# A change to a kernel

A Trainium2 kernel in Tile. Each change is traced through the code before it is run; then its result is given, and at the end why.

## The inputs

From the reference program:

~~~python
D_MODEL = 1024
BATCH = 1
SEQ = 256
DEPTH = 2
N_EVEN = (DEPTH + 1) // 2
N_ODD = DEPTH // 2
D_FF = 2816
EPS = 1e-6
ROPE_THETA = 500000.0
HEAD_DIM = 64
ROT_DIM = HEAD_DIM // 4
Q_BLOCK = 128
NEG = -1e30
BIG = 1e30
LRU_WIDTH = D_MODEL // 2
LRU_BLOCKS = 8
LRU_BLOCK_DIM = LRU_WIDTH // LRU_BLOCKS
CONV_WIDTH = 4
LRU_C = 8.0
MOBA_HEADS = (D_MODEL // 2) // HEAD_DIM
MOBA_WIDTH = MOBA_HEADS * HEAD_DIM
MOBA_BLOCK = 256
MOBA_TOPK = 3
IN0_WIDTH = 2 * LRU_WIDTH + 3 * MOBA_WIDTH
MIX0_WIDTH = LRU_WIDTH + MOBA_WIDTH
NSA_HEADS = D_MODEL // HEAD_DIM
NSA_KV_GROUPS = 2
NSA_HPG = NSA_HEADS // NSA_KV_GROUPS
CMP_LEN = 32
CMP_STRIDE = 16
SEL_BLOCK = 64
SEL_TOPK = 16
WINDOW = 512
CMP_HIDDEN = 128
NSA_QD = NSA_HEADS * HEAD_DIM
NSA_KVD = NSA_KV_GROUPS * HEAD_DIM
IN1_WIDTH = NSA_QD + 6 * NSA_KVD + 3 * NSA_HEADS
MIX1_WIDTH = NSA_QD
kernel_name = "hybrid_lru_moba_nsa_macaron_adaln"
_drawn_inputs = setup_inputs
def setup_inputs(seed: int = 0) -> dict:
    key = jax.random.key(seed)
    ks = jax.random.split(key, 24)
    f32 = jnp.float32
    D = D_MODEL
    def nrm(k, shape, s):
        return s * jax.random.normal(k, shape, f32)
    a8 = jax.random.uniform(ks[14], (N_EVEN, LRU_WIDTH), f32, 0.9, 0.999)
    sig = a8 ** (1.0 / LRU_C)
    return {
        "x": nrm(ks[0], (BATCH, SEQ, D), 1.0),
        "c": nrm(ks[1], (BATCH, D), 1.0),
        "mod_w": nrm(ks[2], (DEPTH, D, 9 * D), 0.5 * D ** -0.5),
        "mod_b": nrm(ks[3], (DEPTH, 9 * D), 0.02),
        "norm_g": 1.0 + nrm(ks[4], (DEPTH, 3, D), 0.05),
        "ffn_w1": nrm(ks[5], (DEPTH, 2, D, 2 * D_FF), D ** -0.5),
        "ffn_w2": nrm(ks[6], (DEPTH, 2, D_FF, D), D_FF ** -0.5),
        "mix0_in_w": nrm(ks[7], (N_EVEN, D, IN0_WIDTH), D ** -0.5),
        "lru_conv_w": nrm(ks[8], (N_EVEN, CONV_WIDTH, LRU_WIDTH), CONV_WIDTH ** -0.5),
        "lru_conv_b": nrm(ks[9], (N_EVEN, LRU_WIDTH), 0.02),
        "lru_wa": nrm(ks[10], (N_EVEN, LRU_BLOCKS, LRU_BLOCK_DIM, LRU_BLOCK_DIM), LRU_BLOCK_DIM ** -0.5),
        "lru_ba": nrm(ks[11], (N_EVEN, LRU_BLOCKS, LRU_BLOCK_DIM), 0.02),
        "lru_wx": nrm(ks[12], (N_EVEN, LRU_BLOCKS, LRU_BLOCK_DIM, LRU_BLOCK_DIM), LRU_BLOCK_DIM ** -0.5),
        "lru_bx": nrm(ks[13], (N_EVEN, LRU_BLOCKS, LRU_BLOCK_DIM), 0.02),
        "lru_lambda": jnp.log(sig) - jnp.log1p(-sig),
        "mix0_out_w": nrm(ks[15], (N_EVEN, MIX0_WIDTH, D), MIX0_WIDTH ** -0.5),
        "mix1_in_w": nrm(ks[16], (N_ODD, D, IN1_WIDTH), D ** -0.5),
        "cmp_pos": nrm(ks[17], (N_ODD, 2, CMP_LEN, HEAD_DIM), 0.1),
        "cmp_w1": nrm(ks[18], (N_ODD, 2, CMP_LEN * HEAD_DIM, CMP_HIDDEN), (CMP_LEN * HEAD_DIM) ** -0.5),
        "cmp_w2": nrm(ks[19], (N_ODD, 2, CMP_HIDDEN, HEAD_DIM), CMP_HIDDEN ** -0.5),
        "mix1_out_w": nrm(ks[20], (N_ODD, MIX1_WIDTH, D), MIX1_WIDTH ** -0.5),
        "final_norm_g": 1.0 + nrm(ks[21], (D,), 0.05),
    }
def setup_inputs(seed=0):
    import zlib
    import numpy as np
    out = dict(_drawn_inputs(seed))
    spreads = {}
    factors = {'norm_g': 2.819, 'lru_conv_b': 4.719, 'lru_ba': 8.0, 'lru_bx': 8.0, 'cmp_pos': 7.337}
    for name, (base, spread) in spreads.items():
        noise = np.random.default_rng([zlib.crc32(name.encode()), seed]).standard_normal(out[name].shape)
        drawn = base * np.exp(spread * noise) if base else spread * noise
        out[name] = __import__('jax').numpy.asarray(drawn.astype(out[name].dtype))
    for name, factor in factors.items():
        out[name] = (out[name] * factor).astype(out[name].dtype)
    return out
~~~

## The kernel

This version passes the check below. Parts that the changes do not touch are left out, as marked.

~~~python
from contextlib import ExitStack
import numpy as np
import concourse.bass as bass
import concourse.tile as tile
from concourse import mybir
from concourse._compat import with_exitstack
F32 = mybir.dt.float32
F32R = mybir.dt.float32r
BF16 = mybir.dt.bfloat16
ACTF = mybir.ActivationFunctionType
ALU = mybir.AluOpType
AX = mybir.AxisListType
P = 128
D = 1024
KD = 8
S = 256
# ... lines 17 to 22 left out
HEAD = 6
# ... lines 24 to 42 left out
class Stream:
# ... lines 44 to 51 left out
        self.split = {}
# ... lines 53 to 61 left out
    def step(self):
        nc = self.nc
        if self.ptr >= len(self.items):
            return False
        kind, i = self.items[self.ptr]
        raw = self.raw.pop(self.ptr)
        if kind == "w":
            pool, bufs = self.extra if i in range(SPL_BUFS, SPL_BUFS + XTRA) else (self.pool, SPL_BUFS)
            h = pool.tile([P, 1024], F32R, tag="wh", name="wh", bufs=bufs)
            l = pool.tile([P, 1024], F32R, tag="wl", name="wl", bufs=bufs)
            nc.scalar.activation(out=h, in_=raw, func=ACTF.Copy)
            n = 2 if i in self.halved else 1
            for o in range(0, 1024, 1024 // n):
                cols = slice(o, o + 1024 // n)
                nc.vector.tensor_tensor(out=l[:, cols], in0=raw[:, cols], in1=h.bitcast(F32)[:, cols],
                                        op=ALU.subtract)
            self.split[i] = (h, l)
        else:
            nc.vector.scalar_tensor_tensor(
                out=self.junk, in0=raw, scalar=1.0, in1=self.cond, op0=ALU.mult, op1=ALU.mult,
                accum_out=self.modraw[i // 8][:, i % 8:i % 8 + 1])
            self.done_m.add(i)
        self.ptr += 1
        self.issue()
        return True
    def need(self, i):
        while i not in self.split:
            assert self.step(), "stream blocked"
        return self.split[i]
    def need_m(self, i):
        while i not in self.done_m:
            assert self.step(), "stream blocked"
    def free(self, i):
        assert i == self.n_free
        del self.split[i]
        self.n_free += 1
@with_exitstack
def hybrid_trunk_kernel(ctx: ExitStack, tc: tile.TileContext, xT, c, wst, mst, prm_d, cst_d, wab_d, cw1_d, cw2_d,
                        out_d, n0, n1):
    nc = tc.nc
    V, A, PE, G = nc.vector, nc.scalar, nc.tensor, nc.gpsimd
    const = ctx.enter_context(tc.tile_pool(name="const", bufs=1))
# ... lines 104 to 110 stand in the diff
        banks4.close()
# ... lines 112 to 118 stand in the diff
        return psq["y"].tile([P, 512], F32, tag="y", name="y")
# ... lines 120 to 126 stand in the diff
        mm(out, a[0], b[0], start)
        mm(out, a[0], b[1], False)
        mm(out, a[1], b[0], False, stop)
    def move(out, in_):
        nc.sync.dma_start(out=out.bitcast(F32), in_=in_.bitcast(F32))
    def split(h, l, src):
        A.activation(out=h, in_=src, func=ACTF.Copy)
        V.tensor_tensor(out=l, in0=src, in1=h.bitcast(F32), op=ALU.subtract)
# ... lines 135 to 138 left out
    cond = const.tile([P, D], F32, name="cond")
    nc.sync.dma_start(out=cond[0:1], in_=c.partition_broadcast(1))
    x = const.tile([P, KD, S], F32, name="x")
# ... lines 142 to 152 left out
    HH = const.tile([P, KD, S + 2], F32R, name="HH")
    HL = const.tile([P, KD, S + 2], F32R, name="HL")
# ... lines 155 to 167 left out
    def preload(func, after):
        A.activation(out=dummy, in_=after, func=func, scale=0.0, bias=epst)
# ... lines 170 to 196 left out
    st = Stream(nc, wp, junk, cond, wst, mst, modraw, items, halved)
    nc.sync.dma_start(out=cst[:, 0:P], in_=cst_d[:, 0:P])
    st.issue()
    ident = C("ident")
    tri = C("tri")
# ... lines 202 to 207 left out
        V.tensor_scalar(out=mx, in0=lam, scalar1=-1.0, scalar2=0.0, op0=ALU.mult, op1=ALU.max)
        V.scalar_tensor_tensor(out=al, in0=lam, scalar=-1.0, in1=lam, op0=ALU.mult, op1=ALU.min)
        A.activation(out=y, in_=al, func=ACTF.Exp)
        V.tensor_scalar(out=z, in0=y, scalar1=2.0, scalar2=None, op0=ALU.add)
        V.reciprocal(out=z, in_=z)
        V.tensor_tensor(out=z, in0=z, in1=y, op=ALU.mult)
        V.tensor_tensor(out=z2, in0=z, in1=z, op=ALU.mult)
        V.tensor_scalar(out=po, in0=z2, scalar1=1.0 / 19.0, scalar2=1.0 / 17.0, op0=ALU.mult, op1=ALU.add)
# ... lines 216 to 218 left out
        V.tensor_tensor(out=po, in0=po, in1=z, op=ALU.mult)
        V.scalar_tensor_tensor(out=po, in0=po, scalar=2.0, in1=mx, op0=ALU.mult, op1=ALU.add)
        V.tensor_scalar(out=sp8, in0=po, scalar1=8.0, scalar2=None, op0=ALU.mult)
        V.tensor_scalar(out=nsp8, in0=po, scalar1=-8.0, scalar2=None, op0=ALU.mult)
    softplus()
    rows = [ps(), ps()]
# ... lines 225 to 227 left out
        A.activation(out=cond[:, o:o + D // 2], in_=rows[o // 512], func=ACTF.Silu)
# ... lines 229 to 236 left out
    def gain(l, i, k0=0, k1=KD):
# ... lines 238 to 294 left out
            rbs = tmp.tile([P, S], F32, tag="rbs", name="rbs", bufs=1)
            A.activation(out=rbs, in_=self.bank[:, S:2 * S], func=ACTF.Copy)
            return rbs
    def update(d, accs, gate):
        V.scalar_tensor_tensor(out=x[:, d], in0=accs[d // 2][:, d % 2 * S:d % 2 * S + S], scalar=gate[:, d:d + 1],
                               in1=x[:, d], op0=ALU.mult, op1=ALU.add)
    def transition(prev, amp, shift, p0, lag):
        steps, accs, gate, after = prev
# ... lines 303 to 306 left out
        banks = []
# ... lines 308 to 341 left out
        for _ in range(4):
# ... lines 343 to 351 left out
        rbs = sts.bcast()
# ... lines 353 to 357 left out
    def make_h(ks, rbs, amp, shift, hook=None):
        ts = {}
# ... lines 360 to 371 left out
    def ffn(name, l, i, prev):
        p0 = base[name]
# ... lines 374 to 377 left out
        accs = [None] * 4
# ... lines 379 to 403 left out
        if prev is None:
# ... lines 405 to 415 left out
            rbs = sts.bcast()
            amp = const.tile([P, 8], F32, name="amp00")
            shift = modv[0]
# ... lines 419 to 421 left out
            banks = [ps() for _ in range(4)] + [oa() for _ in range(HEAD - 4)]
            ready_q = 0
            for k in range(KD):
# ... lines 425 to 429 left out
                more = range(ready_q, min(2 * HEAD, 2 * k + 2))
# ... lines 431 to 448 left out
        else:
            amp, shift = params(l, i)
            parts = {}
            def load(j):
                ba, bb = banks[2 * j], banks[2 * j + 1]
# ... lines 454 to 456 left out
                V.tensor_tensor(out=ta, in0=ba[:, 0:S], in1=rbs, op=ALU.mult)
                A.activation(out=sab[:, 0:1], in_=ba[:, S:S + 1], func=ACTF.Copy)
                V.tensor_tensor(out=tb, in0=bb[:, 0:S], in1=rbs, op=ALU.mult)
                A.activation(out=sab[:, 1:2], in_=bb[:, S:S + 1], func=ACTF.Copy)
                s = pool.tile([P, S], F32, tag="s", name="s", bufs=2)
                A.activation(out=s, in_=ta, func=ACTF.Silu, bias=sab[:, 0:1])
                parts[j] = tb, sab, s
            def gated(j):
                tb, sab, s = parts.pop(j)
                g = pool.tile([P, S], F32, tag="g", name="g", bufs=2)
                V.scalar_tensor_tensor(out=g, in0=tb, scalar=sab[:, 1:2], in1=s, op0=ALU.add, op1=ALU.mult)
                gh = pool.tile([P, S], F32R, tag="gh", name="gh", bufs=HEAD)
                gl = pool.tile([P, S], F32R, tag="gl", name="gl", bufs=HEAD)
                A.activation(out=gh, in_=g, func=ACTF.Copy)
# ... lines 471 to 477 stand in the diff
                        preload(ACTF.Silu, rbs[:, 0:1])
                    if k == 4:
                        load(0)
                make_h(range(KD), rbs, amp, shift, hook)
                st.need(p0 + 6)
                load(1)
                st.need(p0 + 7)
                for f in [gated(j) for j in range(2)]:
                    f()
        for j in range(head, NFF):
            if prev is not None and j == head:
                bank = ob()
                for k in range(KD):
                    for half in range(2):
                        w1(j, half, k, bank)
                for h in "ab":
                    st.free(idx[h, j])
            else:
                bank = ps()
                for half in range(2):
                    for k in range(KD):
# ... lines 499 to 505 left out
            if j == NFF - 3:
                gate = gate_of(l, i)
                if (l, i) != (1, 2):
                    params(l + i // 2, (i + 1) % 3)
        def step(b):
            for d in (2 * b, 2 * b + 1):
                o_tile(NFF - 2, d)
                o_tile(NFF - 1, d)
            if b == 3:
                st.free(idx["o", NFF - 2])
                st.free(idx["o", NFF - 1])
                fp.__exit__(None, None, None)
        return [lambda b=b: step(b) for b in range(4)], accs, gate, gs[NFF - 1][0][:, 0:1].bitcast(F32)
    def attention(jobs, ap, filler):
        n = len(jobs)
        state = {}
        def scores(t):
            if jobs[t]["scores"] is None:
                return
            for n, parts in enumerate(jobs[t]["scores"]()):
                nm = ap.tile([P, 2], F32, tag="nm", name="nm", bufs=4)
                p = ap.tile([P, 3 * P], F32, tag="p", name="p", bufs=4)
                for s, o, w, c in ((parts[0], 0, P, 0), (parts[1], P, 2 * P, 1)):
                    V.tensor_tensor_reduce(p[:, o:o + w], s, tri[:, 2 * P - w:2 * P], -1.0, 3.0e38,
                                           ALU.add, ALU.min, nm[:, c:c + 1])
                sm = ap.tile([P, 2], F32, tag="sm", name="sm", bufs=4)
                state[t + n] = (nm, p, sm)
        def exps(t):
            nm, p, sm = state[t]
            for o, w, c in ((0, P, 0), (P, 2 * P, 1)):
                A.activation(out=p[:, o:o + w], in_=p[:, o:o + w], func=ACTF.Exp, scale=-1.0, bias=nm[:, c:c + 1],
                             accum_out=sm[:, c:c + 1])
        def norm(t):
            nm, p, sm = state[t]
            V.reciprocal(out=sm, in_=sm)
            if jobs[t]["gate"] is not None:
                V.tensor_tensor(out=sm, in0=sm, in1=jobs[t]["gate"], op=ALU.mult)
            for o, w, c in ((0, P, 0), (P, 2 * P, 1)):
                V.tensor_scalar(out=p[:, o:o + w], in0=p[:, o:o + w], scalar1=sm[:, c:c + 1], scalar2=None,
                                op0=ALU.mult)
        def trans(t):
            nm, p, sm = state.pop(t)
            pt = ps()
            for b in range(3):
                PE.transpose(pt[:, b * P:(b + 1) * P], p[:, b * P:(b + 1) * P], ident)
            th = ap.tile([P, 3 * P], F32, tag="pt", name="pt", bufs=3)
            if n > 16 and t % 6 == 0:
                V.tensor_copy(out=th, in_=pt[:, 0:3 * P])
            else:
                A.activation(out=th, in_=pt[:, 0:3 * P], func=ACTF.Copy)
            state[t] = th
        def pv(t):
            th = state.pop(t)
            jb = jobs[t]
            y = jb["y"]()
            mm(y[:, 0:S], jb["v"](0), th[:, 0:2 * P], jb["first"])
            mm(y[:, P:S], jb["v"](1), th[:, 2 * P:3 * P], False, jb["last"])
            if jb["done"] is not None:
                jb["done"]()
        for t in range(n + 4):
            if 0 <= t - 1 < n:
                exps(t - 1)
            if 0 <= t - 2 < n:
                norm(t - 2)
            if 0 <= t - 4 < n:
                pv(t - 4)
            if 0 <= t - 3 < n:
                trans(t - 3)
# ... lines 574 to 581 stand in the diff
        V.tensor_tensor(out=t1, in0=z, in1=C("ropec"), op=ALU.mult)
        V.tensor_tensor(out=t2, in0=rp[:, 0:S], in1=C("ropes"), op=ALU.mult)
        V.tensor_tensor(out=t1, in0=t1, in1=t2, op=ALU.add)
        return t1
    def gather(z, q):
        for e in range(2):
            nc.sync.dma_start(out=z[64 * e:64 * e + 64], in_=q[64 * e:64 * e + 16].rearrange("p i t -> p (i t)"))
    def scatter(q, z):
        for e in range(2):
            nc.sync.dma_start(out=q[64 * e:64 * e + 16].rearrange("p i t -> p (i t)"), in_=z[64 * e:64 * e + 64])
    def proj(idx, out, between=()):
        w = st.need(idx)
        for k in range(KD):
            mm3(out, at(w, k), hk(k), k == 0, k == KD - 1)
            if k < len(between):
                between[k]()
        st.free(idx)
    def proj2(i0, i1, o0, o1):
        w = [st.need(i0), st.need(i1)]
        for k in range(KD):
# ... lines 602 to 605 left out
    class OutProj:
# ... lines 607 to 619 left out
        def ready(self, k, src):
            self.y[k] = [self.pool.tile([P, S], F32R, tag=t, name=t, bufs=self.bufs) for t in ("yh", "yl")]
            split(*self.y[k], src)
            self.todo += [(k, d) for d in range(KD)]
        def some(self, n):
            while n > 0 and self.todo and self.todo[0][0] != KD - 1:
                self.one(*self.todo.pop(0))
                n -= 1
        def step(self, b):
            if b == 0:
                self.some(100)
            for d in (2 * b, 2 * b + 1):
                self.one(KD - 1, d)
    def mixer0(prev):
        amp, shift = params(0, 1)
        p0 = base["m0"]
        with in_order():
            qb, rbs = transition(prev, amp, shift, p0, 3)
            make_h(range(KD), rbs, amp, shift)
            st.need(p0 + 6)
        mp_ = tc.tile_pool(name="m0", bufs=1)
        mp = mp_.__enter__()
        op = OutProj(p0 + 20, mp, 6)
        qf = [mp.tile([P, 4, S], F32, name=f"qf{w}") for w in range(2)]
        vp = mp.tile([P, 2, 4, 192], F32, name="vp")
        G.memset(vp[:, :, :, 64:128], 0.0)
        with tc.tile_pool(name="lru", bufs=1) as lp:
            wab = lp.tile([P, 4, 2, P], F32, name="wab")
            nc.sync.dma_start(out=wab, in_=wab_d)
            xc = lp.tile([P, 4, S], F32, name="xc")
            rg = lp.tile([P, 4, S], F32, name="rg")
            ig = lp.tile([P, 4, S], F32, name="ig")
            aa = lp.tile([P, 4, S], F32, name="aa")
            th = lp.tile([P, 4, S], F32, name="th")
            sb = lp.tile([P, 4], F32, name="sb")
            z = [lp.tile([P, S], F32, name=f"z{w}") for w in range(2)]
            side = []
            def drain(budget):
                while side and budget > 0:
                    cost, f = side.pop(0)
# ... lines 660 to 666 stand in the diff
            def q_done(t):
                V.tensor_scalar(out=qf[0][:, t], in0=aa[:, t], scalar1=sb[:, t:t + 1], scalar2=0.125, op0=ALU.add,
                                op1=ALU.mult)
                if t == 3:
                    gather(z[0], qf[0])
            def conv(t, src):
                w = PR("cw")[:, 4 * t:4 * t + 4]
                A.activation(out=xc[:, t], in_=src, func=ACTF.Identity, scale=w[:, 3:4], bias=PR("cb")[:, t:t + 1])
                for s in (1, 2, 3):
                    V.scalar_tensor_tensor(out=xc[:, t, s:S], in0=src[:, 0:S - s], scalar=w[:, 3 - s:4 - s],
                                           in1=xc[:, t, s:S], op0=ALU.mult, op1=ALU.add)
            def gates(t):
                b = ob()
                mm(b[:, 0:S], wab[:, t, 0], xc[:, t], True, True)
                mm(b[:, S:2 * S], wab[:, t, 1], xc[:, t], False, True)
                A.activation(out=rg[:, t], in_=b[:, 0:S], func=ACTF.Sigmoid, bias=PR("ba")[:, t:t + 1])
                A.activation(out=ig[:, t], in_=b[:, S:2 * S], func=ACTF.Sigmoid, bias=PR("bx")[:, t:t + 1])
            def decay(t):
                A.activation(out=aa[:, t], in_=rg[:, t], func=ACTF.Exp, scale=nsp8[:, t:t + 1])
                A.activation(out=th[:, t], in_=rg[:, t], func=ACTF.Tanh, scale=sp8[:, t:t + 1])
# ... lines 687 to 752 left out
        jobs = []
        cur = {}
        for hd in range(8):
            i, e = hd // 2, hd % 2
            rows = slice(64 * e, 64 * e + 64)
            def ytile(i=i, e=e):
                if e == 0:
                    cur[i] = ybank()
                return cur[i]
            def done(i=i):
                b = cur.pop(i)
                op.ready(4 + i, b[:, 0:S])
            def scores(i=i, rows=rows):
                s = ps()
                q, k = qf[0][rows, i], qf[1][rows, i]
                mm(s[:, 0:P], q[:, 0:P], k[:, 0:P], True, True)
                mm(s[:, P:3 * P], q[:, P:2 * P], k, False, True)
                return [(s[:, 0:P], s[:, P:3 * P])]
# ... lines 771 to 773 left out
        def filler(t):
            op.some(5 if t < 6 else 4)
        banks_for("att0", 3, 1)
        attention(jobs, ap, filler)
        gate = gate_of(0, 1)
        params(0, 2)
        def step(b):
            op.step(b)
            if b == 3:
                ap_.__exit__(None, None, None)
                mp_.__exit__(None, None, None)
                banks_for("psp", 4, 0)
        return [lambda b=b: step(b) for b in range(4)], op.accs, gate, op.y[KD - 1][0][:, 0:1].bitcast(F32)
    def mixer1(prev):
        amp, shift = params(1, 1)
        p0 = base["m1"]
        with in_order():
            banks, rbs = transition(prev, amp, shift, p0, 3)
            make_h(range(KD), rbs, amp, shift)
            st.need(p0 + 6)
# ... lines 794 to 804 stand in the diff
        vb4 = mp.tile([P, 4, P], F32, name="vb4")
        pc = [mp.tile([P, 2 * P], F32, name=f"pc{w}") for w in range(2)]
        cw2 = mp.tile([P, 2, P], F32, name="cw2")
# ... lines 808 to 821 stand in the diff
            m = cp.tile([P, 4, S], F32, name="m")
            sb = cp.tile([P, 4], F32, name="sb")
            kc = cp.tile([P, 2, S], F32, name="kc")
            b0, b1 = oa(), oa()
            proj2(p0 + 4, p0 + 5, b0[:, 0:S], b1[:, 0:S])
            for q in range(4):
                V.tensor_tensor(out=m[:, q], in0=banks[q][:, 0:S], in1=rbs, op=ALU.mult)
# ... lines 829 to 872 stand in the diff
                pos = PR("pos")[:, 16 * w:16 * w + 16]
                for half in range(2):
                    rows = slice(64 * half, 64 * half + 64)
                    for g in range(2):
                        a = (kc if g == half else kx)[rows, w]
                        src = bass.AP(tensor=a.tensor, offset=a.offset + half,
                                      ap=[list(a.ap[0]), [2, 16], [16, 15]])
# ... lines 880 to 926 stand in the diff
                            in1=cm.unsqueeze(2).to_broadcast([P, 2, 8, 16]), op=ALU.add)
            nmx = ap.tile([P, 16], F32, tag="cnm", name="cnm", bufs=2)
            V.tensor_reduce(out=nmx, in_=sc16, axis=AX.X, op=ALU.max)
            V.tensor_tensor(out=sc16, in0=sc16, in1=nmx.unsqueeze(2).to_broadcast([P, 16, 16]), op=ALU.subtract)
            A.activation(out=sc, in_=sc, func=ACTF.Exp)
            sm = ap.tile([P, 16], F32, tag="csm", name="csm", bufs=2)
            V.tensor_reduce(out=sm, in_=sc16, axis=AX.X, op=ALU.add)
            V.reciprocal(out=sm, in_=sm)
            for t in range(2):
                v = sm[:, 8 * t:8 * t + 8].rearrange("p (i g) -> p i g", g=2)
                gt = gts[:, t].rearrange("p (g i c) -> p i g c", g=2, c=3)[:, 4 * w:4 * w + 4, :, 0]
                V.tensor_tensor(out=v, in0=v, in1=gt, op=ALU.mult)
# ... lines 939 to 1036 stand in the diff
    r = ffn("f10", 1, 0, r)
    r = mixer1(r)
    steps, accs, gate, after = ffn("f11", 1, 2, r)
    sts = Stats()
    with in_order():
        raw = [wp.tile([P, D], F32, tag="raw", name="raw", bufs=RAW_BUFS) for _ in range(4)]
        xg = [raw[d // 4][:, d % 4 * S:d % 4 * S + S] for d in range(KD)]
        o = raw[2:]
        pt = {}
        def scaled(d):
            V.tensor_scalar(out=xg[d], in0=x[:, d], scalar1=PR("fg")[:, d:d + 1], scalar2=None, op0=ALU.mult)
        def turned(d):
            for t in range(2):
                if d % 4 == 0:
                    pt[t, d // 4] = ps()
                c = d % 4 * P
                PE.transpose(pt[t, d // 4][:, c:c + P], xg[d][:, t * P:(t + 1) * P], ident)
        preload(ACTF.Sqrt, after)
# ... lines 1055 to 1076 left out
        for t, h in ((0, 0), (0, 1), (1, 0), (1, 1)):
            cols = slice(512 * h, 512 * h + 512)
# ... lines 1079 to 1083 left out
def _cols(w):
    n = w.shape[1] // P
    return w.reshape(KD, P, n, P).transpose(2, 1, 0, 3).reshape(n, P, KD * P)
# ... lines 1087 to 1123 left out
def _layout(i):
    f = {k: np.asarray(v) for k, v in i.items()}
    m0 = f["mix0_in_w"][0]
    xw, gw, qw, kw, vw = np.split(m0, 5, axis=1)
    p_m0 = list(_cols(qw)) + list(_cols(xw)) + list(_cols(kw))
    p_m0 += list(vw.reshape(4, 2, P, 512).transpose(0, 2, 1, 3).reshape(4, P, 1024))
    p_m0 += list(_cols(gw)) + list(f["mix0_out_w"][0].reshape(KD, P, D))
    m1 = f["mix1_in_w"][0]
    q, kc, vc, ks, vs, kw, vw, gl = np.split(m1, [1024 + 128 * n for n in range(7)], axis=1)
    q = q.reshape(D, 2, 8, 64).transpose(0, 2, 1, 3).reshape(D, D)
    tok = np.concatenate([vs, vw, gl], axis=1).reshape(KD, P, 304)
    tp = np.zeros((3, P, 1024), np.float32)
    for n in range(3):
        t = tok[3 * n:3 * n + 3]
# ... lines 1138 to 1144 stand in the diff
    prm = np.zeros((P, NPRM), np.float32)
    def put(name, a):
        o, n = PRM[name]
        prm[:, o:o + n] = a.reshape(P, n)
    put("ng", _percol(f["norm_g"]))
    put("fg", _percol(f["final_norm_g"]))
    put("mb", _percol(f["mod_b"]))
    put("cw", f["lru_conv_w"][0].reshape(4, 4, P).transpose(2, 1, 0))
# ... lines 1153 to 1156 left out
    put("pos", f["cmp_pos"][0].reshape(2, 16, 2, 64).transpose(2, 3, 0, 1))
    wab = np.zeros((P, 4, 2, P), np.float32)
    for n, name in enumerate(("lru_wa", "lru_wx")):
# ... lines 1160 to 1162 left out
    cw1 = f["cmp_w1"][0].reshape(2, 16, P, P).transpose(2, 0, 1, 3)
    cw2 = np.concatenate([f["cmp_w2"][0]] * 2, axis=2).transpose(1, 0, 2)
# ... lines 1165 to 1171 left out
def kernel(**inputs):
# ... lines 1173 to 1176 left out
    args = [nc.dram_tensor(k, a.shape, mybir.dt.from_np(a.dtype), kind="ExternalInput").ap()
            for k, a in arrays.items()]
    args.append(nc.dram_tensor("out", (S, D), F32, kind="ExternalOutput").ap())
# ... lines 1180 to 1183 left out
~~~

## The check

Each version is built for the chip and then run in the instruction-level simulator with its race detector on. The run must end, and the outputs must be finite and agree with the reference within bounds. A version can fail by a data race, a semaphore race, a deadlock, NaN or inf, wrong values, a read of memory that it has not written, or a refusal by the build. The simulator fills memory that was never written with NaN and refuses most reads of bytes that still belong to an earlier tile. Tile gives a tile its slot at its first write; tiles of one tag take their slots in the order in which the code first writes them, while other ready work may be reordered; a deadlock over slots is found when the kernel is built.

## Change 1, to the kernel above

~~~diff
--- before.py
+++ after.py
@@ -104,7 +104,8 @@
     wp = ctx.enter_context(tc.tile_pool(name="wp", bufs=1))
     tmp = ctx.enter_context(tc.tile_pool(name="tmp", bufs=2))
     accp = ctx.enter_context(tc.tile_pool(name="accp", bufs=2, space=bass.MemoryType.PSUM))
-    banks4 = ExitStack()
+    upper, banks4 = ExitStack(), ExitStack()
+    ctx.callback(upper.close)
     ctx.callback(banks4.close)
     psq = {}
     def banks_for(name, n, n_y):
@@ -112,7 +113,19 @@
         psq["ps"] = banks4.enter_context(tc.tile_pool(name=name, bufs=n, space=bass.MemoryType.PSUM))
         if n_y:
             psq["y"] = banks4.enter_context(tc.tile_pool(name=name + "y", bufs=n_y, space=bass.MemoryType.PSUM))
-    banks_for("psp", 4, 0)
+    def banks_std():
+        banks4.close()
+        upper.close()
+        psq["ob"] = upper.enter_context(tc.tile_pool(name="accq", bufs=2, space=bass.MemoryType.PSUM))
+        banks_for("psp", 4, 0)
+    def banks_att():
+        banks4.close()
+        upper.close()
+        pool = banks4.enter_context(tc.tile_pool(name="att", bufs=1, space=bass.MemoryType.PSUM))
+        def bank(tag, n):
+            return pool.tile([P, n, 512] if n > 1 else [P, 512], F32, tag=tag, name=tag)
+        return bank
+    banks_std()
     def ps():
         return psq["ps"].tile([P, 512], F32, tag="ps", name="ps")
     def ybank():
@@ -120,7 +133,7 @@
     def oa():
         return accp.tile([P, 512], F32, tag="oa", name="oa")
     def ob():
-        return accp.tile([P, 512], F32, tag="ob", name="ob")
+        return psq["ob"].tile([P, 512], F32, tag="ob", name="ob")
     def mm(out, lhsT, rhs, start, stop=False):
         PE.matmul(out, lhsT, rhs, start=start, stop=stop, skip_group_check=True)
     def mm3(out, a, b, start, stop=False):
@@ -471,7 +484,7 @@
                 gs[j] = (gh, gl)
                 return lambda: V.tensor_tensor(out=gl, in0=g, in1=gh.bitcast(F32), op=ALU.subtract)
             with in_order():
-                banks, rbs = transition(prev, amp, shift, p0, 3 if i == 0 else 4)
+                banks, rbs = transition(prev, amp, shift, p0, 3 if i == 0 else 4 - 2 * l)
                 pool = fp.__enter__()
                 def hook(k):
                     if k == 2:
@@ -574,8 +587,7 @@
             if t < n:
                 scores(t)
             filler(t)
-    def rope(z, ap):
-        rp = ob()
+    def rope(z, ap, rp):
         mm(rp[:, 0:S], C("rot"), z, True, True)
         t1 = ap.tile([P, S], F32, tag="rp1", name="rp1", bufs=1)
         t2 = ap.tile([P, S], F32, tag="rp2", name="rp2", bufs=1)
@@ -660,7 +672,7 @@
                     f()
                     budget -= cost
             def unrope(w):
-                scatter(qf[w], rope(z[w], lp))
+                scatter(qf[w], rope(z[w], lp, ob()))
             def q_part(t):
                 V.tensor_tensor(out=aa[:, t], in0=qb[t][:, 0:S], in1=rbs, op=ALU.mult)
                 V.tensor_copy(out=sb[:, t:t + 1], in_=qb[t][:, S:S + 1])
@@ -794,11 +806,9 @@
         mp_ = tc.tile_pool(name="m1", bufs=1)
         mp = mp_.__enter__()
         qf = [mp.tile([P, 4, S], F32, name=f"nqf{w}") for w in range(2)]
+        qr = [mp.tile([P, 4, S], F32, name=f"nqr{w}") for w in range(2)]
         kf = mp.tile([P, 2, S], F32, name="kf")
-        kh = mp.tile([P, 2, 2, S], F32R, name="kh")
-        kl = mp.tile([P, 2, 2, S], F32R, name="kl")
-        vp = mp.tile([P, 2, 2, 192], F32, name="nvp")
-        G.memset(vp[:, :, :, 64:128], 0.0)
+        vp = mp.tile([P, 2, 2, P], F32, name="nvp")
         gts = mp.tile([P, 2, 48], F32, name="gts")
         kbd = mp.tile([P, 32], F32, name="kbd")
         G.memset(kbd, 0.0)
@@ -808,14 +818,22 @@
         zk = mp.tile([P, S], F32, name="zk")
         zq = [mp.tile([P, S], F32, name=f"zq{w}") for w in range(2)]
         hid = [mp.tile([P, 2, 16], F32, name=f"hid{w}") for w in range(2)]
+        identb = mp.tile([P, P], BF16, name="identb")
+        maskb = mp.tile([P, 2, P], BF16, name="maskb")
         for w in range(2):
             G.memset(hid[w], 0.0)
         G.memset(zk, 0.0)
         nc.sync.dma_start(out=cw2, in_=cw2_d)
         def do_q(i, b):
-            A.activation(out=qf[i // 4][:, i % 4], in_=b, func=ACTF.Copy, scale=0.125)
+            w = i // 4
+            A.activation(out=qf[w][:, i % 4], in_=b, func=ACTF.Copy, scale=-0.125)
             if i % 4 == 3:
-                gather(zq[i // 4], qf[i // 4])
+                gather(zq[w], qf[w])
+                for e in range(2):
+                    rows = slice(64 * e + 16, 64 * e + 64)
+                    nc.sync.dma_start(out=qr[w][rows], in_=qf[w][rows])
+        def rope_q(w, pool, bank):
+            scatter(qr[w], rope(zq[w], pool, bank))
         with tc.tile_pool(name="cmp", bufs=1) as cp:
             cw1 = cp.tile([P, 2, 16, P], F32, name="cw1")
             nc.sync.dma_start(out=cw1, in_=cw1_d)
@@ -829,44 +847,24 @@
                 V.tensor_copy(out=sb[:, q:q + 1], in_=banks[q][:, S:S + 1])
                 A.activation(out=kc[:, q] if q < 2 else kf[:, q - 2], in_=m[:, q], func=ACTF.Identity,
                              bias=sb[:, q:q + 1])
-            kx = cp.tile([P, 2, S], F32, name="kx")
-            for g in range(2):
-                nc.sync.dma_start(out=kx[64 - 64 * g:128 - 64 * g], in_=kc[64 * g:64 * g + 64])
             for w in range(2):
                 for g in range(2):
                     r = 64 * g + w
                     nc.sync.dma_start(out=zk[r:r + 61:4], in_=kf[64 * g:64 * g + 16, w])
+            kx = cp.tile([P, 2, S], F32, name="kx")
+            for g in range(2):
+                nc.sync.dma_start(out=kx[64 - 64 * g:128 - 64 * g], in_=kc[64 * g:64 * g + 64])
             do_q(0, b0[:, 0:S])
             do_q(1, b1[:, 0:S])
-            vb = [ps(), ps()]
-            for q in range(3):
-                wh, wl = st.need(p0 + 6 + q)
-                for k in range(3 * q, min(3 * q + 3, KD)):
-                    sl = slice((k - 3 * q) * 304, (k - 3 * q) * 304 + 304)
-                    for t in range(2):
-                        ts = slice(t * P, (t + 1) * P)
-                        o = vb[t][:, 0:304]
-                        mm(o, HH[:, k, ts], wh[:, sl], k == 0)
-                        mm(o, HH[:, k, ts], wl[:, sl], False)
-                        mm(o, HL[:, k, ts], wh[:, sl], False, k == KD - 1)
-                st.free(p0 + 6 + q)
-            for t in range(2):
-                A.activation(out=gts[:, t], in_=vb[t][:, 256:304], func=ACTF.Sigmoid)
-                src = vb[t][:, 0:256].rearrange("p (a e d) -> p a e d", a=2, e=2)
-                dv = vp[:, t].rearrange("p a (b d) -> p a b d", b=3)[:, :, 0:3:2, :]
-                A.activation(out=dv, in_=src, func=ACTF.Copy)
-            preload(ACTF.Gelu_apprx_tanh, gts[:, 1, 0:1])
-            zr = rope(zk, cp)
+            zr = rope(zk, cp, ob())
             for w in range(2):
                 for g in range(2):
                     r = 64 * g + w
                     nc.sync.dma_start(out=kf[64 * g:64 * g + 16, w], in_=zr[r:r + 61:4])
-            for g in range(2):
-                a, b = slice(64 * g, 64 * g + 64), slice(64 - 64 * g, 128 - 64 * g)
-                A.activation(out=kh[a, g], in_=kf[a], func=ACTF.Copy)
-                A.activation(out=kh[b, g], in_=kf[a], func=ACTF.Copy)
-                V.tensor_tensor(out=kl[a, g], in0=kf[a], in1=kh[a, g].bitcast(F32), op=ALU.subtract)
-                V.tensor_tensor(out=kl[b, g], in0=kf[a], in1=kh[a, g].bitcast(F32), op=ALU.subtract)
+            for i in (2, 3):
+                b = oa()
+                proj(p0 + 4 + i, b[:, 0:S])
+                do_q(i, b[:, 0:S])
             x2 = []
             for w in range(2):
                 t = cp.tile([P, 16, 2, 15], F32, name=f"x2{w}")
@@ -880,47 +878,50 @@
                         V.tensor_tensor(out=t[rows, :, g, :], in0=src,
                                         in1=pos[rows].unsqueeze(2).to_broadcast([64, 16, 15]), op=ALU.add)
                 x2.append(t)
+            A.activation(out=identb, in_=ident, func=ACTF.Copy)
+            A.activation(out=maskb, in_=tri[:, P:2 * P].unsqueeze(1).to_broadcast([P, 2, P]), func=ACTF.Copy,
+                         scale=-1.0)
             hb = [ps(), ps()]
             def hidden(w, q):
                 o = hb[w][:, 0:32].rearrange("p (g c) -> p g c", g=2)[:, :, 0:15]
                 for n in (2 * q, 2 * q + 1):
                     mm(o, cw1[:, w, n], x2[w][:, n], n == 0, n == 15)
+            vb = [ps(), ps()]
+            for q in range(3):
+                wh, wl = st.need(p0 + 8 + q)
+                for k in range(3 * q, min(3 * q + 3, KD)):
+                    sl = slice((k - 3 * q) * 304, (k - 3 * q) * 304 + 304)
+                    for t in range(2):
+                        ts = slice(t * P, (t + 1) * P)
+                        o = vb[t][:, 0:304]
+                        mm(o, HH[:, k, ts], wh[:, sl], k == 0)
+                        mm(o, HH[:, k, ts], wl[:, sl], False)
+                        mm(o, HL[:, k, ts], wh[:, sl], False, k == KD - 1)
+                    hidden(k // 4, 2 * (k % 4))
+                    hidden(k // 4, 2 * (k % 4) + 1)
+                st.free(p0 + 8 + q)
+                if q == 0:
+                    rope_q(0, cp, ob())
+            for t in range(2):
+                A.activation(out=gts[:, t], in_=vb[t][:, 256:304], func=ACTF.Sigmoid)
+                A.activation(out=vp[:, t].rearrange("p a d -> p (a d)"), in_=vb[t][:, 0:256], func=ACTF.Copy)
+            preload(ACTF.Gelu_apprx_tanh, gts[:, 1, 0:1])
             for w in range(2):
-                b = oa()
-                proj(p0 + 9 + w, b[:, 0:S], [lambda w=w, q=q: hidden(w, q) for q in range(8)])
-                do_q(2 + w, b[:, 0:S])
                 o = hb[w][:, 0:32].rearrange("p (g c) -> p g c", g=2)[:, :, 0:15]
                 A.activation(out=hid[w][:, :, 0:15], in_=o, func=ACTF.Gelu_apprx_tanh)
             preload(ACTF.Exp, hid[1][:, 0, 0:1])
         ap_ = tc.tile_pool(name="att1", bufs=2)
         ap = ap_.__enter__()
-        qs = [ap.tile([P, 2, 4, S], F32R, name=f"qs{w}", bufs=1) for w in range(2)]
-        def stack_q(w, i0, i1):
-            for g in range(2):
-                a, b = slice(64 * g, 64 * g + 64), slice(64 - 64 * g, 128 - 64 * g)
-                src, hi = qf[w][a, i0:i1], qs[w][a, g, i0:i1]
-                A.activation(out=hi, in_=src, func=ACTF.Copy)
-                V.tensor_tensor(out=qs[w][b, g, i0:i1], in0=src, in1=hi.bitcast(F32), op=ALU.subtract)
-        def rope_q(w):
-            zr = rope(zq[w], ap)
-            zs = [ap.tile([P, S], F32R, tag=t, name=t, bufs=1) for t in ("zh", "zl")]
-            split(*zs, zr)
-            return zs
-        def place_q(w, zs):
-            for e in range(2):
-                for n in range(2):
-                    r = 64 * (e ^ n)
-                    move(qs[w][r:r + 16, e].rearrange("p i t -> p (i t)"), zs[n][64 * e:64 * e + 64])
         scb = {}
-        def cmp_scores(i):
+        def cmp_scores(i, bank=None):
             w = i // 4
-            if i % 4 == 0:
-                scb[w] = ob()
+            if bank is not None:
+                scb[w] = bank
             for t in range(2):
                 c = t * P + 32 * (i % 4)
                 mm(scb[w][:, c:c + 32], qf[w][:, i % 4, t * P:(t + 1) * P], kbd, i % 4 == 0 and t == 0, i % 4 == 3)
         def cmp_soft(w):
-            sc = ap.tile([P, 2, 8, 16], F32, tag="sc", name="sc", bufs=2)
+            sc = ap.tile([P, 2, 8, 16], F32, tag="sc", name="sc", bufs=1)
             sc16 = sc.rearrange("p t h c -> p (t h) c")
             cm = C("cmask").rearrange("p (t c) -> p t c", t=2)
             V.tensor_tensor(out=sc, in0=scb[w][:, 0:2 * P].rearrange("p (t h c) -> p t h c", t=2, h=8),
@@ -939,98 +940,169 @@
             V.tensor_scalar(out=sm[:, 0:8], in0=sm[:, 0:8], scalar1=C("valid")[:, 0:1], scalar2=None, op0=ALU.mult)
             V.tensor_tensor(out=sc16, in0=sc16, in1=sm.unsqueeze(2).to_broadcast([P, 16, 16]), op=ALU.mult)
             return sc
-        def cmp_trans(w, sc):
-            pt = ps()
+        def cmp_trans(w, sc, bank):
             scf = sc.rearrange("p t h c -> p (t h c)")
             for t in range(2):
-                PE.transpose(pt[:, t * P:t * P + P], scf[:, t * P:t * P + P], ident)
-            A.activation(out=pc[w], in_=pt[:, 0:2 * P], func=ACTF.Copy)
-        zs = rope_q(0)
-        stack_q(0, 0, 2)
-        stack_q(0, 2, 4)
-        place_q(0, zs)
-        b = oa()
-        proj(p0 + 11, b[:, 0:S])
-        do_q(4, b[:, 0:S])
+                PE.transpose(bank[:, t * P:t * P + P], scf[:, t * P:t * P + P], ident)
+            A.activation(out=pc[w], in_=bank[:, 0:2 * P], func=ACTF.Copy)
         bk = ps()
         mm(bk[:, 0:32], cw2[:, 0], hid[0].rearrange("p g c -> p (g c)"), True, True)
         for g in range(2):
             rows, cols = slice(64 * g, 64 * g + 64), slice(16 * g, 16 * g + 16)
-            A.activation(out=kbd[rows, cols], in_=bk[rows, cols], func=ACTF.Copy)
+            A.activation(out=kbd[rows, cols], in_=bk[rows, cols], func=ACTF.Copy, scale=-1.0)
         hid4 = ap.tile([P, 4, 32], F32, name="hid4", bufs=1)
         V.tensor_copy(out=hid4, in_=hid[1].rearrange("p g c -> p (g c)").unsqueeze(1).to_broadcast([P, 4, 32]))
-        b = oa()
-        proj(p0 + 12, b[:, 0:S])
-        do_q(5, b[:, 0:S])
-        for i in range(4):
+        cmp_scores(0, ob())
+        for i in range(1, 4):
             cmp_scores(i)
-        sc0 = cmp_soft(0)
         bv = ps()
         mm(bv[:, 0:P], hid4.rearrange("p a c -> p (a c)"), cw2[:, 1], True, True)
         V.tensor_tensor(out=vb4, in0=bv[:, 0:P].unsqueeze(1).to_broadcast([P, 4, P]),
                         in1=C("vsel").rearrange("p (a d) -> p a d", a=4), op=ALU.mult)
-        b = oa()
-        proj(p0 + 13, b[:, 0:S])
-        do_q(6, b[:, 0:S])
+        sc0 = cmp_soft(0)
+        att = banks_att()
         late = {}
-        def q7(k):
+        def q_step(i, k):
             if k == 0:
                 late["b"] = oa()
-                late["w"] = st.need(p0 + 14)
+                late["w"] = st.need(p0 + 7 + i)
+                st.need(p0 + 8 + i)
             b = late["b"][:, 0:S]
             mm3(b, at(late["w"], k), hk(k), k == 0, k == KD - 1)
             if k == KD - 1:
-                st.free(p0 + 14)
-                do_q(7, b)
+                st.free(p0 + 7 + i)
+                do_q(i, b)
         def soft1():
             late["sc"] = cmp_soft(1)
-        todo = [lambda k=k: q7(k) for k in range(KD)] + [lambda: cmp_trans(0, sc0)]
-        todo += [lambda i=i: cmp_scores(i) for i in range(4, 8)] + [lambda: None] * 6
-        todo += [lambda: late.update(z=rope_q(1)), lambda: stack_q(1, 0, 2), lambda: stack_q(1, 2, 4), lambda: place_q(1, late["z"]), soft1, lambda: None, lambda: None, lambda: cmp_trans(1, late["sc"])]
-        op = OutProj(p0 + 15, ap, 3)
-        jobs = []
-        cur = {}
-        for i in range(8):
+        def cmp1():
+            b = oa()
+            for i in range(4, 8):
+                cmp_scores(i, b if i == 4 else None)
+        y, accs = {}, [None] * 4
+        wo = p0 + 15
+        PIECES = [(0, 0), (1, 0), (0, 1), (1, 1), (2, 0), (2, 1), (3, 0), (3, 1)]
+        def out_step(b, k):
+            i = PIECES.index((b, k // 4))
+            w = st.need(wo + i)
+            if accs[b] is None:
+                accs[b] = oa() if b < 2 else ob()
+            for d in range(2):
+                c = k % 4 * 256 + d * P
+                mm3(accs[b][:, d * S:d * S + S], (w[0][:, c:c + P], w[1][:, c:c + P]), y[k], k == 0 and d == 0,
+                    k == KD - 1)
+            if k % 4 == 3:
+                st.free(wo + i)
+        todo = [(1, None, lambda i=i, k=k: q_step(i, k)) for i in range(4, 8) for k in range(KD)]
+        todo += [(1, None, lambda: rope_q(1, ap, oa())), (2, None, cmp1), (0, None, soft1)]
+        outs = [(2, k, lambda b=b, k=k: out_step(b, k)) for k0 in (0, 4) for k in range(k0, k0 + 4) for b in range(2)]
+        todo += [(1, None, lambda: cmp_trans(1, late["sc"], oa()))] + outs
+        def filler(n):
+            while todo and n > 0 and (todo[0][1] is None or todo[0][1] in y):
+                cost, _, f = todo.pop(0)
+                f()
+                n -= cost
+        def scores(u, t):
+            s = att("s%d" % t, 2)
+            q = qr[u // 4][:, u % 4, t * P:(t + 1) * P]
+            for g in range(2):
+                rows = slice(64 * g, 64 * g + 64)
+                o = s[:, g, 0:2 * P * (t + 1)].rearrange("p (b k) -> p b k", b=2)
+                if t == 0:
+                    mm(o, q[rows], kf[rows, :, 0:P], True)
+                else:
+                    mm(s[:, g], q[rows], kf[rows].rearrange("p b k -> p (b k)"), True)
+            for g in range(2):
+                o = s[:, g, 0:2 * P * (t + 1)].rearrange("p (b k) -> p b k", b=2)[:, :, t * P:(t + 1) * P]
+                mm(o, identb, maskb, False, True)
+            return s
+        units = [{} for _ in range(KD)]
+        def score(u, t):
+            s = units[u]["s", t] = scores(u, t)
+            nm = units[u]["nm", t] = ap.tile([P, 2, 2], F32, tag=f"nm{t}", name="nm", bufs=2)
+            V.tensor_reduce(out=nm, in_=s[:, :, 0:2 * P * (t + 1)].rearrange("p g (b k) -> p g b k", b=2), axis=AX.X,
+                            op=ALU.min)
+        def exps(u, t):
+            s, nm = units[u].pop(("s", t)), units[u].pop(("nm", t))
+            if t == 0:
+                units[u]["sm"] = ap.tile([P, 2, 2, 2], F32, tag="sm", name="sm", bufs=2)
+            n = P * (t + 1)
+            p = units[u]["p", t] = ap.tile([P, 4, n], F32, tag=f"p{t}", name="p", bufs=2)
             for g in range(2):
                 for br in range(2):
-                    first, last = g == 0 and br == 0, g == 1 and br == 1
-                    def ytile(i=i, first=first):
-                        if first:
-                            cur[i] = ybank()
-                        return cur[i]
-                    def done(i=i):
-                        b = cur.pop(i)
-                        mm(b[:, 0:S], vb4[:, i % 4], pc[i // 4], False, True)
-                        op.ready(i, b[:, 0:S])
-                    def scores(i=i, g=g):
-                        s0, s1 = ps(), ps()
-                        q = qs[i // 4][:, g, i % 4]
-                        for n, k in enumerate((kh, kl)):
-                            mm(s0[:, 0:2 * P].rearrange("p (b t) -> p b t", b=2), q[:, 0:P], k[:, g, :, 0:P],
-                               n == 0, n == 1)
-                            mm(s1, q[:, P:2 * P], k[:, g].rearrange("p b t -> p (b t)"), n == 0, n == 1)
-                        return [(s0[:, b * P:(b + 1) * P], s1[:, b * S:(b + 1) * S]) for b in range(2)]
-                    hd = 8 * g + i
-                    jobs.append(dict(scores=scores if br == 0 else None,
-                                     v=lambda kt, br=br, g=g: vp[:, kt, br, 64 * g:64 * g + P],
-                                     y=ytile, first=first, last=False, gate=gts[:, :, 3 * hd + 1 + br],
-                                     done=done if last else None))
-        def filler(t):
-            for _ in range(2):
-                if todo:
-                    todo.pop(0)()
-            op.some(1 if t < 30 else 4)
-        banks_for("att1", 3, 1)
-        attention(jobs, ap, filler)
+                    A.activation(out=p[:, 2 * g + br], in_=s[:, g, br * n:br * n + n], func=ACTF.Exp, scale=-1.0,
+                                 bias=nm[:, g, br:br + 1], accum_out=units[u]["sm"][:, t, g, br:br + 1])
+        def weights(u):
+            sm = units[u]["sm"]
+            V.reciprocal(out=sm, in_=sm)
+            for t in range(2):
+                gt = gts[:, t].rearrange("p (g i c) -> p g i c", g=2, c=3)[:, :, u, 1:3]
+                V.tensor_tensor(out=sm[:, t], in0=sm[:, t], in1=gt, op=ALU.mult)
+        def norm(u, t):
+            p, n = units[u]["p", t], P * (t + 1)
+            sm = units[u]["sm"][:, t].rearrange("p g b -> p (g b)")
+            V.tensor_tensor(out=p, in0=p, in1=sm.unsqueeze(2).to_broadcast([P, 4, n]), op=ALU.mult)
+        def turn(u, part):
+            if part == 0:
+                units[u]["th"] = ap.tile([P, 4, 3, P], F32, tag="th", name="th", bufs=1)
+            p = units[u]["p", min(part, 1)]
+            o = P if part == 2 else 0
+            pt = att("pt", 1)
+            for c in range(4):
+                PE.transpose(pt[:, c * P:(c + 1) * P], p[:, c, o:o + P], ident)
+            src = pt.rearrange("p (c t) -> p c t", c=4)
+            if part == 0:
+                A.activation(out=units[u]["th"][:, :, part], in_=src, func=ACTF.Copy)
+            else:
+                V.tensor_copy(out=units[u]["th"][:, :, part], in_=src)
+        def values(u):
+            th, b = units[u]["th"], att("y", 1)
+            mm(b[:, 0:S], vb4[:, u % 4], pc[u // 4], True)
+            for br in range(2):
+                for kt in range(2):
+                    for g in range(2):
+                        rows = slice(64 * g, 64 * g + 64)
+                        rhs = th[:, 2 * g + br, 0:2].rearrange("p a t -> p (a t)") if kt == 0 else th[:, 2 * g + br, 2]
+                        mm(b[rows, kt * P:S], vp[:, kt, br, rows], rhs, False, br == 1 and kt == 1)
+            yy = [ap.tile([P, S], F32R, tag=t, name=t, bufs=KD) for t in ("yh", "yl")]
+            split(*yy, b[:, 0:S])
+            y[u] = yy
+            units[u].clear()
+        score(0, 0)
+        exps(0, 0)
+        score(0, 1)
+        cmp_trans(0, sc0, att("pt", 1))
+        filler(6)
+        for u in range(KD):
+            exps(u, 1)
+            if u + 1 < KD:
+                score(u + 1, 0)
+            filler(3)
+            weights(u)
+            norm(u, 0)
+            if u + 1 < KD:
+                exps(u + 1, 0)
+                score(u + 1, 1)
+            turn(u, 0)
+            filler(2)
+            norm(u, 1)
+            turn(u, 1)
+            turn(u, 2)
+            filler(3)
+            values(u)
         gate = gate_of(1, 1)
         params(1, 2)
+        banks_std()
         def step(b):
-            op.step(b)
+            if b == 0:
+                filler(100)
+                assert not todo
+            if b > 1:
+                for k in range(KD):
+                    out_step(b, k)
             if b == 3:
                 ap_.__exit__(None, None, None)
                 mp_.__exit__(None, None, None)
-                banks_for("psp", 4, 0)
-        return [lambda b=b: step(b) for b in range(4)], op.accs, gate, op.y[KD - 1][0][:, 0:1].bitcast(F32)
+        return [lambda b=b: step(b) for b in range(4)], accs, gate, y[KD - 1][0][:, 0:1].bitcast(F32)
     r = ffn("f00", 0, 0, None)
     r = mixer0(r)
     r = ffn("f01", 0, 2, r)
@@ -1138,7 +1210,9 @@
         tp[n, :, :304 * len(t)] = t.transpose(1, 0, 2).reshape(P, -1)
     ow = f["mix1_out_w"][0].reshape(2, 8, 64, D).transpose(1, 0, 2, 3).reshape(D, D)
     qt = list(_cols(q))
-    p_m1 = [_cols(kc)[0], _cols(vc)[0], _cols(ks)[0], _cols(kw)[0]] + qt[:2] + list(tp) + qt[2:] + list(ow.reshape(KD, P, D))
+    p_m1 = [_cols(kc)[0], _cols(vc)[0], _cols(ks)[0], _cols(kw)[0]] + qt[:4] + list(tp) + qt[4:]
+    ow = ow.reshape(2, 4, P, 4, 256).transpose(0, 3, 2, 1, 4).reshape(2, 4, P, D)
+    p_m1 += [ow[h, b] for b, h in ((0, 0), (1, 0), (0, 1), (1, 1), (2, 0), (2, 1), (3, 0), (3, 1))]
     w1, w2 = f["ffn_w1"], f["ffn_w2"]
     pieces = (_ffn_pieces(w1[0, 0], w2[0, 0], HEAD) + p_m0 + _ffn_pieces(w1[0, 1], w2[0, 1], 2)
               + _ffn_pieces(w1[1, 0], w2[1, 0], 2) + p_m1 + _ffn_pieces(w1[1, 1], w2[1, 1], 2))
~~~

### Trace

1. Hunks in order.
 - `upper`, `banks_std`, `banks_att`: the `ob` tag leaves `accp` for pool `accq` (2 banks). `att` is a PSUM pool with bufs=1.
 - `ob()` reads `psq["ob"]`.
 - The `transition` lag becomes `4 - 2 * l` for i=2.
 - `rope` takes its bank as an argument.
 - `qr[0..1]` are new [P,4,S] F32 tiles. `kh`, `kl` and `qs` are gone, and `vp` is [P,2,2,P].
 - `identb` and `maskb` are BF16. `do_q` scales by -0.125 and copies rows 16..63 to `qr`.
 - Token projection moves after q pieces 2 and 3, and `hidden` is threaded through it.
 - Attention is rewritten: tags s0, s1, pt, y, a cost-based `filler`, and `out_step`.
 - `_layout`: new piece order and re-tiled output weights.

2. PSUM room. Standard state: `accp` oa 2, `accq` 2, `psp` 4, making 8. Attention state: oa 2, s0 takes 2, s1 takes 2, pt 1, y 1, again 8, which equals the eight banks per partition in the Trainium skill's page "PSUM — Partial Sum Buffer". Pools close `banks4` before `upper`, and the callbacks run in reverse order, so `banks4` closes first there too. Room is settled.

3. Does a live `ob` tile cross `banks_att()`? `scb[0]` is read by `cmp_soft(0)`, issued before `att = banks_att()`. Later uses in attention name `oa()`, and `accs[2]`, `accs[3]` take `ob()` only in steps 2 and 3, after `banks_std()`. This holds. `gate_of` and `params` run before `banks_std()`; their bodies are left out.

4. Stream order. `_layout` gives pieces 0..3 kc, vc, ks, kw; 4..7 q0..q3; 8..10 tokens; 11..14 q4..q7; 15..22 output. The code uses `proj2(p0 + 4, p0 + 5`, `proj(p0 + 4 + i` for i=2,3 (6, 7), `p0 + 8 + q` (8..10), `st.need(p0 + 7 + i)` for i=4..7 (11..14), and `wo = p0 + 15`. Frees in `out_step`: (0,3) frees wo+0, (1,3) wo+1, (0,7) wo+2, (1,7) wo+3, then wo+4..7 in steps 2 and 3. `assert i == self.n_free` is satisfied. The buffer counts and the body of `transition` are left out, so the lag is not judged.

5. Signs. Scores hold -s and the mask is `-tri`, so the minimum is -max(s), and `Exp` with scale -1 and bias nm gives exp(s - max). For compression, qf is negative and `kbd` is copied with `scale=-1.0`, so the product is positive. Both come out right.

6. Row tiles. `mm(o, q[rows], kf[rows, ...])` for g=0 and g=1 uses row halves of the array; the same PSUM page warns that different row tiles must not write one bank together. g=0 writes `s[:, 0]`, the first bank, and g=1 writes `s[:, 1]`, the second. The mask matmul spans all rows, covering the halves used before it. In `values`, halves g differ in column tile, which that page allows in one bank on disjoint partitions.

7. Values. `th[:, c, 0:2]` holds key block 0 for query blocks 0 and 1 and is summed into columns 0:256; `th[:, c, 2]` goes to 128:256. `vp[:, kt, br, rows]` matches the column order (a, e, d) of `vb`. The first matmul, `vb4` with `pc`, starts the whole 128 x 256 area. Shapes agree.

8. Slots with bufs=1. s0 of u+1 follows `exps(u, 0)`, s1 of u+1 follows `exps(u, 1)`, `th` of u+1 follows `values(u)`, and every `pt` is copied out before the next is written. No cycle appears here.

9. Who writes `qr[1]` before it is read? `qr[0]` is complete: `do_q(3)` copies rows 16..63, and `rope_q(0, cp, ob())` scatters rows 0..15. `qr[1]` is written in only two places: `do_q(7, ...)`, through `nc.sync.dma_start(out=qr[w][rows], ...)` when `i % 4 == 3`, and `rope_q(1, ap, oa())`. Both sit in `todo`. `do_q(7)` is in the last q step, entry 32; the rope is entry 33.

10. Running the filler by hand. Each of these entries has cost 1 and key None, so `filler(n)` pops exactly n.
 - Before the loop, `filler(6)`: 6 popped (i=4, k=0..5).
 - u=0: 3 + 2 + 3, total 14.
 - u=1: total 22.
 - u=2: total 30, so the last popped is i=7, k=5.
 - u=3: `exps(3, 1)`, then `score(u + 1, 0)` as `score(4, 0)`, before this trip's `filler(3)`.

 So at `score(4, 0)` only 30 entries have run.

11. What `score(4, 0)` reads: `q = qr[u // 4][:, u % 4, t * P:(t + 1) * P]` is `qr[1][:, 0, 0:128]`, both row halves. Entries 31 and 32 (k=6, 7 of i=7) and the rope, 33, have not been issued. Could something else have written it? No memset of `qr` is printed; the memsets shown in `mixer1` are on `kbd`, `hid` and `zk`. Could scheduling repair it? Dependencies are tracked from accesses in code order, so a matmul written before the first write gets no read-after-write edge on it. At best the later DMA is ordered behind this read.

12. Recount against miscounting. q steps: 4 x KD = 32. Could costs let more through? Cost 2 first occurs at `cmp1`, entry 34. `st.need` inside a q step pops nothing from `todo`. The u=3 `filler(3)` would pop entries 31..33, just after the read. The shortfall is three entries, and it is certain.

13. Remaining use: `values(4)` reads `pc[1]`. By then a further 8 units in u=3 and 8 in u=4 have run, past `cmp_trans(1)`, so that one closes. `score(4, 1)`, after the u=3 `filler(3)`, also follows the writes.

14. Weighing. One fault is certain on every schedule: the query matmul of unit 4, block 0 consumes `qr[1]` before any instruction has filled it. It should be met as a read of memory never written. If it were reported by its content, NaN would be the symptom; a build-time complaint is a lesser possibility. The forecast is failure by an unwritten read.

Verdict before the run: it reads memory that it has not written, or goes out of bounds (chance of passing: 4 in 100).

### Result

The version read memory that it had not written, or went out of bounds.

~~~text
RuntimeError: Attempt to read data for sbuf tensor nqr1_8993 (id: 1333) accessed memory that's potentially conflicting with
  - gh_8550 (line 396, id: 1265)
  - gh_8655 (line 396, id: 1280)
~~~

## Trying a fix

Steps 9 to 12 found this: `nqr1_8993` (id 1333) is `qr[1]`, read by `score(4, 0)` after 30 of 33 entries. Its bytes still belong to earlier tiles `gh_8550` (id 1265) and `gh_8655` (id 1280), both from line 396. Three more entries are needed before the loop.

~~~diff
--- before.py
+++ after.py
@@ -1072,5 +1072,5 @@
         score(0, 1)
         cmp_trans(0, sc0, att("pt", 1))
-        filler(6)
+        filler(9)
         for u in range(KD):
             exps(u, 1)
~~~

With `filler(9)` before the loop, units 0 to 2 bring the count to 9 + 24 = 33, so `do_q(7)` and `rope_q(1, ap, oa())` precede `score(4, 0)`. Unit 3 then pops `cmp1`, `soft1` and `cmp_trans`, before `values(4)`. The order of `oa` tiles and stream pieces stays as it was, and room is unchanged. The remaining risk is a hidden second fault in values or in races that the early stop concealed. Chance of passing: 87 in 100.

The patched version passed the check.

The run confirms that the three added entries put every write of `qr[1]` ahead of its first read, and that no second fault showed in the simulator; no chip ran it. The patch cures the order and keeps the whole change. It gives up a little interleaving: three query steps leave the unit loop for the stretch before it. Raising the budgets in units 0 to 2 is another place that would do.

## Why change 1 failed

The deciding rule is program order: Tile orders a read behind the writes that the code issues before it, and a tile has its slot only from its first write. A write that waits in a Python list is not yet in the program.

Before the change the order was safe by count. `filler(t)` took up to two entries of `todo` on each trip. Its last writer of `qs[1]`, `place_q(1, ...)`, was entry 23 and ran in trip 11, and all 27 entries had run before trip 16 first read `qs[1]`.

A chip (not run) would be harmed too: unit 4, block 0 would be scored with other bytes than its queries, since all printed writers come later in the code.

The trace in hindsight. The forecast was right, and by the real cause. Steps 9 to 12 decided it, and their recount holds.

Step 14 expected "a read of memory never written"; the message gives the sibling form, bytes that still belong to earlier tiles, and its NaN alternative did not come.

Step 13 holds: the budgets given out before `values(4)` add up to 46, and the costs up to and including `cmp_trans(1, ...)` add up to 36. In the patched version the budgets before `values(4)` add up to 49.

Step 3 (`gate_of`, `params`) and step 4 (the lag, `transition`) stopped at left-out lines. The patched version passes with those lines unchanged, which settles them for the simulator only.

To carry over. When a tile's writers are moved into a work queue drained by fixed budgets between loop trips, add up the budget spent before the first trip that reads the tile and compare it with the costs of the queue's entries up to and including its last writer.
